# A change to a kernel

A Trainium2 kernel in raw Bass. Each change is traced through the code before it is run; then its result is given, and at the end why.

## The inputs

From the reference program:

~~~python
D_MODEL = 2048
BATCH = 1
SEQ = 256
DEPTH = 2
N_A = DEPTH // 2
N_B = DEPTH - N_A
SSM_WIDTH = D_MODEL
SSM_GROUP = 16
SSM_GROUPS = SSM_WIDTH // SSM_GROUP
SSM_STATE = 64
N_HEADS = 16
N_KV = 4
HPG = N_HEADS // N_KV
HEAD_DIM = D_MODEL // N_HEADS
ATT_WIDTH = N_HEADS * HEAD_DIM
N_BRANCH = 3
CMP_LEN = 32
CMP_STRIDE = 16
SEL_LEN = 64
SEL_TOPK = 16
WINDOW = 512
WIN_QBLOCK = 128
SEL_QCHUNK = 32
SEL_BONUS = 1e3
NEG = -1e30
EPS = 1e-6
DEPTH_2 = 1
GDN_HEADS = 8
GDN_HEAD_DIM = 128
GDN_WIDTH = GDN_HEADS * GDN_HEAD_DIM
GDN_CONV = 4
GDN_CHUNK = 64
MOBA_HEADS = 8
MOBA_HEAD_DIM = 128
MOBA_WIDTH = MOBA_HEADS * MOBA_HEAD_DIM
MOBA_BLOCK = 256
MOBA_TOPK = 3
MOBA_Q_CHUNK = 16
REL_BUCKETS = 32
REL_MAX_DIST = 2048
D_FF = ((8 * D_MODEL // 3 + 255) // 256) * 256
PROJ_SPLITS = (GDN_WIDTH,) * 4 + (GDN_HEADS,) * 2 + (MOBA_WIDTH,) * 3 + (D_MODEL,) * 2
D_PROJ = sum(PROJ_SPLITS)
RMS_EPS = 1e-6
NEG_INF = -1e30
_drawn_inputs = setup_inputs
def setup_inputs(seed=0):
    out = dict(first_inputs(seed))
    for name, value in second_inputs(seed + 1).items():
        if name != "x":
            out[name + "_2"] = value
    return out
def setup_inputs(seed=0):
    import zlib
    import numpy as np
    out = dict(_drawn_inputs(seed))
    spreads = {}
    factors = {'norm_g': 8.0,
     'mod_b': 8.0,
     'ssm_lam_re': 8.0,
     'ssm_b_glu': 8.0,
     'kv_norm_g': 8.0,
     'kv_mod_b': 8.0,
     'cmp_pe': 8.0,
     'cmp_b1': 8.0,
     'cmp_b2': 26.499,
     'q_norm_w_2': 6.084,
     'k_norm_w_2': 5.703}
    for name, (base, spread) in spreads.items():
        noise = np.random.default_rng([zlib.crc32(name.encode()), seed]).standard_normal(out[name].shape)
        drawn = base * np.exp(spread * noise) if base else spread * noise
        out[name] = __import__('jax').numpy.asarray(drawn.astype(out[name].dtype))
    for name, factor in factors.items():
        out[name] = (out[name] * factor).astype(out[name].dtype)
    return out
~~~

## The kernel

This version passes the check below. Parts that the changes do not touch are left out, as marked.

~~~python
import math
from contextlib import ExitStack
import numpy as np
import concourse.bass as bass
import concourse.mybir as mybir
F32 = mybir.dt.float32
ALU = mybir.AluOpType
ACT = mybir.ActivationFunctionType
AX_X = mybir.AxisListType.X
ds = bass.ds
P = 128
T = 256
TT = T // P
D = 2048
KD = D // P
QUARTER = KD // 4
RING = 4
SLOT_COLS = 256
SLOT = KD * SLOT_COLS
# ... lines 20 to 44 left out
CONSTS = [("ident", 128), ("causal", 256), ("cum", 128), ("same", 128), ("decay_neg", 128),
# ... lines 46 to 76 left out
def build(nc, t):
    ctx = ExitStack()
    with ctx:
        def sb(name, shape):
            return ctx.enter_context(nc.sbuf_tensor(name, shape, F32))
        def sem(name):
            return ctx.enter_context(nc.semaphore(name))
        ring = sb("ring", [P, RING, SLOT])
        xT = sb("xT", [P, KD, T])
        hT = sb("hT", [P, KD, T])
        arena = sb("arena", [P, 6 * 4096])
        E = sb("E", [P, 2048])
        W = sb("W", [P, 2048])
# ... lines 90 to 94 left out
        w_gate = sb("w_gate", [P, KD, 48])
        w_beta = sb("w_beta", [P, KD, 16])
# ... lines 97 to 100 left out
        c_act = sb("c_act", [P, KD])
        mod = sb("mod", [P, 128])
        gain = sb("gain", [P, KD])
        rstd = sb("rstd", [P, T])
        small = sb("small", [P, 328])
        bank = [ctx.enter_context(nc.psum_tensor(f"bank{k}", [P, 512], F32)) for k in range(RING)]
# ... lines 107 to 117 left out
        ident = cst("ident")
        def A(k, lo=0, n=512):
            return aux[:, 512 * k + lo:512 * k + lo + n]
# ... lines 121 to 198 left out
        def dense(pe, name, act, kd=KD, ready=None):
# ... lines 200 to 218 left out
        def dense_slot(pe, name, i, k, act, ready=None):
            s = slot_ready(pe, name, i, k)
            w = ring[:, s, :].rearrange("p (j n) -> p j n", n=SLOT_COLS)
            for f in range(2):
                for j in range(KD):
                    if ready and f == 0 and j % QUARTER == 0:
                        pe.wait_ge(ready[0], ready[1] + j // QUARTER + 1)
                    last = nc.tensor.matmul(bank[s][:, T * f:T * f + T], w[:, j, P * f:P * f + P], act[:, j, :],
                                            start=j == 0, stop=j == KD - 1)
            last.then_inc(products, 1)
        def dense_piece(s, act, first, count):
            w = ring[:, s, :].rearrange("p (j n) -> p j n", n=SLOT_COLS)
            for m in range(first, first + count):
                f, j = m // KD, m % KD
                last = nc.tensor.matmul(bank[s][:, T * f:T * f + T], w[:, j, P * f:P * f + P], act[:, j, :],
                                        start=j == 0, stop=j == KD - 1)
            if first + count == 2 * KD:
                last.then_inc(products, 1)
        def dense_rows(pe, name, act):
            def body(i, k):
                s = slot_ready(pe, name, i, k)
                w = ring[:, s, :].rearrange("p (j n) -> p j n", n=SLOT_COLS)
                for f in range(TT):
                    for j in range(KD):
                        last = nc.tensor.matmul(bank[s][:, T * f:T * f + T], act[:, j, P * f:P * f + P], w[:, j, :],
                                                start=j == 0, stop=j == KD - 1)
# ... lines 245 to 249 left out
        def mod_pair(dve, name, i, k):
# ... lines 251 to 255 left out
            for j in range(KD):
# ... lines 257 to 262 left out
                if j < KD - 1:
# ... lines 264 to 287 left out
        def mod_rows(n, out):
            w = ring[:, n % RING, :].rearrange("p (j n) -> p j n", n=SLOT_COLS)
            for a in range(KD // 4):
                for q in range(4):
                    j = 4 * a + q
                    last = nc.tensor.matmul(out[32 * q:32 * q + 32, :], c_act[:, j:j + 1].to_broadcast([P, 32]), w[:, j, :],
                                            start=a == 0, stop=a == KD // 4 - 1)
# ... lines 295 to 325 left out
        def pe_mean_square(pe, sq):
            pe.wait_ge(sq_ready, 1)
            for j in range(KD):
                last = nc.tensor.matmul(A(0, 0, T), ones[:], sq[:, T * j:T * j + T], start=j == 0, stop=j == KD - 1)
            last.then_inc(ms_ready, 1)
        sq_sum = [W[:, 1024:1536], W[:, 1536:2048]]
# ... lines 332 to 355 left out
        def act_residual(act, name, dst, k):
            first, sq, sq_gain = SQUARES[name]
            o = COL["final_g"][0]
            def body(i, k):
                s = product_ready(act, name, i, k)
                at = ds(8 * i + 2 * k, 2)
                to, from_ = dst[:, at, :], bank[s][:].rearrange("p (f n) -> p f n", f=2)
                if name == "out":
                    to = to.rearrange("p f (c s) -> p f s c", s=2)
                    from_ = bank[s][:].rearrange("p (f s c) -> p f s c", f=2, s=2)
                nc.scalar.activation(to, from_, ACT.Copy).then_inc(slot_free[s], 1)
# ... lines 367 to 501 left out
        def late_stream(sp, name, first=0, last=None):
# ... lines 503 to 511 left out
        def late_plain(pe, name, k, act, first=0, count=None, ready=None, rows=False):
# ... lines 513 to 546 left out
        def late_split(pe, name, k, x, t_all, halves, first=0, count=None):
# ... lines 548 to 575 left out
        def late_keep(act, name, k):
            n, m = LBASE[name] + k, SPLIT_INDEX[name, k]
            loop_wait(act, late_first, m + 1)
            nc.scalar.copy(join_keep[n % 2], late_bank(n)[0][:, 0:P]).then_inc(late_kept, 1)
        def late_drain(act, name, k, to, func=ACT.Copy, scale=1.0, rows=False):
            n = LBASE[name] + k
            loop_wait(act, late_done, n + 1)
            nc.scalar.activation(to, late_bank(n)[0][:].rearrange("p (f n) -> p f n", f=2), func,
# ... lines 584 to 612 left out
        def dve_join(dve, name, k, to):
            v, n, m = nc.vector, LBASE[name] + k, SPLIT_INDEX[name, k]
            one, two = late_bank(n)
            dst = to.rearrange("p f n -> p (f n)")
# ... lines 617 to 656 left out
        h_quarters = quarters(hT[:])
        zc_halves = four(B(5), 8)
        o_halves = four(hT[:].rearrange("p j n -> p (j n)"), 8)
        _flat = w_gate[:].rearrange("p j n -> p (j n)")
# ... lines 661 to 664 left out
        bra_halves = four(hT[:].rearrange("p j n -> p (j n)")[:, 0:2048], 4)
        brb_halves = four(hT[:].rearrange("p j n -> p (j n)")[:, 2048:4096], 4)
# ... lines 667 to 677 left out
        def sp_params(sp):
            for dst, src in ((w_gate[:].rearrange("p j n -> p (j n)"), t["w_gate"]),
                             (w_beta[:].rearrange("p j n -> p (j n)"), t["w_beta"]),
# ... lines 681 to 689 left out
        def dve_start(dve):
# ... lines 691 to 693 left out
            nc.vector.reduce_sum(sel[:], ident.rearrange("p (a b) -> p a b", b=32)[:, :, 0], AX_X).then_inc(sel_ready, 1)
            dve.drain().then_inc(x_ready, 1)
        ROW_STAGE = [W[:, SLOT_COLS * k:SLOT_COLS * k + SLOT_COLS] for k in range(2)]
# ... lines 697 to 715 left out
        def act_mod0(act):
            for n in range(COUNT["mod0"]):
# ... lines 718 to 720 left out
                nc.scalar.copy(ROW_STAGE[n % 2], bank[n % 2][:, 0:SLOT_COLS]).then_inc(slot_free[n % RING], 1)
# ... lines 722 to 728 left out
        def dve_norm0(dve):
            nc.vector.scalar_tensor_tensor(gain[:], SC0, 1.0, col("norm_g", 0, 16), ALU.add, ALU.mult)
            x4 = xT[:].rearrange("p j (c s) -> p j s c", s=2)
            h4 = hT[:].rearrange("p j (s c) -> p j s c", s=2)
            r4 = rstd[:].rearrange("p (o c s) -> p o s c", o=1, s=2).to_broadcast([P, QUARTER, 2, P])
            for q in range(4):
# ... lines 735 to 737 left out
                for j in range(QUARTER * q, QUARTER * q + QUARTER):
                    last = nc.vector.tensor_scalar(hT[:, j, :], hT[:, j, :], gain[:, j:j + 1], SH0[:, j:j + 1],
# ... lines 740 to 743 left out
        hflat = hT[:].rearrange("p j n -> p (j n)")
# ... lines 745 to 753 left out
        NSIN = [W[:, 1024 * k:1024 * k + 512] for k in range(2)]
        COS = [W[:, 1024 * k + 512:1024 * k + 1024] for k in range(2)]
        dt, mag, turns, c_re, c_im = (small[:, 64 * k:64 * k + 64] for k in range(5))
        mag2 = dt
        t0, t1, t2, t3, t4, t5, t6, t7 = (W[:, 512 + 64 * k:576 + 64 * k] for k in range(8))
# ... lines 759 to 867 left out
        def pe_transposed(pe, b):
# ... lines 869 to 872 left out
            for m in range(4):
                last = nc.tensor.transpose(bank[2 + b % 2][:, P * m:P * m + P], BB[m][:, at], ident)
# ... lines 875 to 882 left out
        def act_transposed(act, b):
            act.wait_ge(bT_ready, b + 1)
            nc.scalar.copy(BT[:, b, :], bank[2 + b % 2][:]).then_inc(bT_kept, 1)
# ... lines 886 to 913 left out
        def act_ssm(act):
# ... lines 915 to 917 left out
            for b in range(SBLOCKS):
# ... lines 919 to 922 left out
                if b % 2:
                    i, k, n, m, row, turn = z_place(b)
                    s = product_ready(act, "z", i, k)
                    nc.scalar.copy(z_all[:, 2 * m:2 * m + 2, :],
# ... lines 927 to 929 left out
                    nc.scalar.copy(rstd[:], bank[3][:, 0:SLOT_COLS]).then_inc(slot_free[row % RING], 1)
# ... lines 931 to 933 left out
        def pe_ssm(pe):
# ... lines 935 to 965 left out
            for b in range(SBLOCKS):
# ... lines 967 to 973 left out
                dense_piece(n % RING, hT, KD * (b % 2), KD)
# ... lines 975 to 1055 left out
            s_all = tiles(B(2))
            def body(i, k):
                s = product_ready(act, "glu", i, k)
                for f in range(2):
                    at = 2 * k + f
                    o = COL["b_glu"][0] + at
                    last = nc.scalar.activation(s_all[:, ds(8 * i + at, 1), :].rearrange("p a n -> p (a n)"),
                                                bank[s][:, T * f:T * f + T], ACT.Sigmoid,
                                                bias=cols[:, ds(8 * i + o, 1)])
                last.then_inc(slot_free[s], 1)
            steps(act, "glu", body)
        def dve_glu(dve):
            dve_z_bias(dve)
            wait_drained(dve, "glu")
            dve.wait_ge(yz_ready, 1)
            for q in range(4):
                nc.vector.tensor_tensor(B(2, 1024 * q, 1024), B(2, 1024 * q, 1024), B(1, 1024 * q, 1024),
                                        ALU.mult).then_inc(glu_ready, 1)
        def pool_glu(pool):
            pool.wait_ge(y_kept, SBLOCKS)
            pool.wait_ge(z_kept, 1)
            nc.gpsimd.tensor_tensor(B(1), B(1), B(0), ALU.mult).then_inc(yz_ready, 1)
        KC, VC, KS, KW = (B(4, 1024 * k, 1024) for k in range(4))
        v_row = E[:].rearrange("p (b t n) -> p b t n", b=2, t=TT)
        cmp_in = [[B(5, 2048 * k + 1024 * h, 1024) for h in range(2)] for k in range(2)]
        q_all = tiles(B(0))
        zn = arena[:, 4096:4 * 4096].rearrange("p (j n) -> p j n", n=T)
        hid = W[:, 0:120].rearrange("p (k n) -> p k n", k=2)
        kcT = W[:, 128:188]
        vcr = W[0:NCMP, 256:768]
        gates = small[:, 0:96].rearrange("p (t n) -> p t n", t=TT)
        qg = B(5, 0, 1024).rearrange("p (h n) -> p h n", h=4)
        vg = W[:, 1024:1536].rearrange("p (b t n) -> p b t n", b=2, t=TT)
        vcg = W[0:NCMP, 1536:1664]
        SS, PP, PT = B(5, 1024, 1024), B(5, 2048, 1024), B(5, 3072, 1024)
        mx, rc = small[:, 96:100], small[:, 100:104]
        cmp_ready = sem("cmp_ready")
        hid_ready = sem("hid_ready")
        hid_act = sem("hid_act")
        cmp_out = sem("cmp_out")
# ... lines 1096 to 1101 stand in the diff
        s_shifted = sem("s_shifted")
        e_ready = sem("e_ready")
        p_ready = sem("p_ready")
        pT_ready = sem("pT_ready")
        pT_kept = sem("pT_kept")
        o_ready = sem("o_ready")
        o_used = sem("o_used")
        att_ready = sem("att_ready")
        def dve_norm1(dve):
            dve_rstd(dve, 1)
            dve_modulated(dve, tiles(B(0)), col("kv_norm_g"), KSC, KSH)
            dve_mods(dve, "kv")
            dve_modulated(dve, hT[:], col("norm_g", 16, 16), SC1, SH1)
        def act_kv(act):
            drain_to(act, "kv", tiles(B(4)))
            def body(i, k):
                s = product_ready(act, "kvrow", i, k)
                nc.scalar.copy(v_row[:, k // 2, :, SLOT_COLS * (k % 2):SLOT_COLS * (k % 2) + SLOT_COLS],
                               bank[s][:].rearrange("p (t n) -> p t n", t=TT)).then_inc(slot_free[s], 1)
            steps(act, "kvrow", body)
        def dve_cmp_in(dve):
            wait_drained(dve, "kv")
            for k, src in ((0, KC), (1, VC)):
                for h in range(2):
                    pe_ = col("pe", 32 * k + 16 * h, 16)
                    last = nc.vector.tensor_tensor(cmp_in[k][h].rearrange("p (a l) -> p a l", l=16),
                                                   src.rearrange("p (a l) -> p a l", l=16), rep(pe_, 64), ALU.add)
            last.then_inc(cmp_ready, 1)
        def pe_cmp(pe):
            pe.wait_ge(cmp_ready, 1)
            for k in range(2):
                s = slot_ready(pe, "cmp", 0, k)
                for l in range(CMP_LEN):
                    x = cmp_in[k][l // 16].rearrange("p (h a l) -> p h a l", h=KV, l=16)
                    x = x[:, :, l // 16:l // 16 + NCMP, l % 16]
                    last = nc.tensor.matmul(bank[s][:, 0:60].rearrange("p (h a) -> p h a", h=KV),
                                            ring[:, s, P * l:P * l + P], x, start=l == 0, stop=l == CMP_LEN - 1)
                last.then_inc(products, 1)
            pe.wait_ge(hid_act, 2)
            nc.tensor.matmul(A(1, 0, 60), cmp_w2[:, 0, :], hid[:, 0, :], start=True, stop=True)
            for h in range(KV):
                last = nc.tensor.matmul(A(2)[0:NCMP, P * h:P * h + P], hid[:, 1, NCMP * h:NCMP * h + NCMP],
                                        cmp_w2[:, 1, :], start=True, stop=True)
            last.then_inc(cmp_out, 1)
        def act_cmp(act):
            for k in range(2):
                s = product_ready(act, "cmp", 0, k)
                nc.scalar.activation(hid[:, k, :], bank[s][:, 0:60], ACT.Gelu_apprx_tanh,
                                     bias=col("cmp_b1", k, 1)).then_inc(hid_act, 1)
                act.wait_ge(hid_act, k + 1)
                act.nop().then_inc(slot_free[s], 1)
            act.wait_ge(cmp_out, 1)
            nc.scalar.activation(kcT, A(1, 0, 60), ACT.Identity, bias=col("cmp_b2", 0, 1)).then_inc(kc_kept, 1)
        def dve_cmp(dve):
            dve.wait_ge(cmp_out, 1)
            nc.vector.tensor_tensor(vcr.rearrange("p (h d) -> p h d", h=KV),
# ... lines 1158 to 1168 stand in the diff
        def two_tiles(x, s):
# ... lines 1170 to 1178 stand in the diff
            for s in range(LCOUNT["zc"]):
                dve_last_sum(dve, "zc", s)
                if s + 1 < LCOUNT["zc"]:
                    dve_sums(dve, "zc", s + 1)
                dve_join(dve, "zc", s, two_tiles(zn, s))
        UNITS = [("cmp", 0), ("cmp", 1), (0, 0), (0, 1), (1, 0), (1, 1)]
        ATT = len(UNITS)
        FILL0, FILL = 10, [(12, 4), (12, 4), (18, 4), (22, 4), (16, 4), (18, 0)]
        ENDS = {}
        _done = FILL0
        for _u, _pieces in enumerate(FILL):
            for _place, _count in enumerate(_pieces):
                for _slot in range(_done // (2 * KD), (_done + _count) // (2 * KD)):
                    ENDS[_slot] = (_u, _place)
                _done += _count
        def act_attend(act):
            def gate_drain(g, u, place):
                for k in range(4):
                    if ENDS[k] == (u, place):
                        at = 4 * g + HEADS * (1 + k // 2) + 2 * (k % 2)
                        late_drain(act, "zs", 4 * g + k, zn[:, at:at + 2, :], ACT.Silu)
            act.drain()
            act.wait_ge(vc_kept, 1)
            for g in range(KV):
                loop_wait(act, o_used, ATT * g + 1)
                nc.scalar.copy(qg, q_all[:, ds(4 * g, 4), :])
                for b in range(2):
                    nc.scalar.copy(vg[:, b], v_row[:, b, :, ds(P * g, P)])
                nc.scalar.copy(vcg, vcr[:, ds(P * g, P)]).then_inc(group_staged, 1)
                for u, (b, f) in enumerate(UNITS):
                    nk = NCMP if b == "cmp" else P * (f + 1)
                    act.wait_ge(s_shifted, ATT * g + u + 1)
                    nc.scalar.activation(PP[:, 0:4 * nk], SS[:, 0:4 * nk], ACT.Exp).then_inc(e_ready, 1)
                    gate_drain(g, u, 0)
                    act.wait_ge(pT_ready, ATT * g + u + 1)
                    if b == "cmp":
                        last = nc.scalar.copy(PT[0:NCMP, 0:512], A(2)[0:NCMP])
                    else:
                        last = nc.scalar.copy(PT[:, 0:512 * (f + 1)], aux[:, 1024:1024 + 512 * (f + 1)])
                    last.then_inc(pT_kept, 1)
                    gate_drain(g, u, 1)
        def pe_attend(pe):
            pe.wait_ge(kc_kept, 1)
            for g in range(KV):
# ... lines 1223 to 1232 left out
                def fill(done, count):
                    while count:
                        k, first = done // (2 * KD), done % (2 * KD)
                        n = min(count, 2 * KD - first)
                        late_plain(pe, "zs", 4 * g + k, hT, first, n)
# ... lines 1238 to 1242 left out
                for u, (b, f) in enumerate(UNITS):
# ... lines 1244 to 1248 left out
                    if b == "cmp":
                        for h in range(HPG):
                            last = nc.tensor.transpose(A(2)[0:NCMP, P * h:P * h + P], PP[:, nk * h:nk * h + nk], ident)
                    else:
                        for kt in range(f + 1):
                            for h in range(HPG):
                                at = nk * h + P * kt
                                last = nc.tensor.transpose(A(2 + kt, P * h, P), PP[:, at:at + P], ident)
# ... lines 1257 to 1269 left out
        def dve_attend(dve):
# ... lines 1271 to 1274 left out
            for g in range(KV):
# ... lines 1276 to 1278 left out
                def shifted(u):
# ... lines 1280 to 1285 left out
                    v.reduce_max(mx, s3, AX_X)
                    dve.drain()
                    v.tensor_tensor(s3, s3, bc(mx, s3.shape[2]), ALU.subtract).then_inc(s_shifted, 1)
                def weights(u):
# ... lines 1290 to 1293 left out
                    v.reduce_sum(rc, p3, AX_X)
# ... lines 1295 to 1309 left out
                    br = 0 if b == "cmp" else b + 1
                    if br and f == 0:
                        n = LBASE["zs"] + 4 * g + 2 * br - 1
                        wait_out(dve, n - 1)
                        wait_out(dve, n)
                    dve.wait_ge(o_ready, ATT * g + u + 1)
                    z = zn[:, ds(4 * g + HEADS * br, 4), P * f:P * f + P]
                    v.tensor_tensor(z, z, A(2).rearrange("p (h n) -> p h n", h=4), ALU.mult).then_inc(o_used, 1)
                for br in (1, 2):
                    dve.drain()
                    z = zn[:, ds(4 * g, 4), :]
                    v.tensor_tensor(z, z, zn[:, ds(4 * g + HEADS * br, 4), :], ALU.add)
            dve.drain().then_inc(att_ready, 1)
        raw = [tiles(B(0, 1024 * k, 1024)) for k in range(2)]
        squares = [B(0, 2048 + 1024 * k, 1024) for k in range(2)]
        roots = [B(1, 1024 * k, 1024) for k in range(2)]
        conv = arena[:, 2 * 4096:2 * 4096 + 6144].rearrange("p (j n) -> p j n", n=T)
        za = tiles(B(1, 2048, 2048))
        qk = conv[:, 0:16, :]
        lg = small[:, 0:32].rearrange("p (t n) -> p t n", t=TT)
        beta, gdec, gcum, glast, ebeta, edec = (small[:, 32 + 16 * k:48 + 16 * k].rearrange("p (t h) -> p t h", t=TT)
                                                for k in range(6))
        sp_a, sp_b = (small[:, 128 + 16 * k:144 + 16 * k].rearrange("p (t h) -> p t h", t=TT) for k in range(2))
        ea = small[:, 160:168]
        egl = small[:, 168:200]
        Gb, betab = B(5, 0, 2048), B(5, 2048, 2048)
        decay = Gb
        wide = [B(4, 0, 2048), B(4, 2048, 2048)]
        EGb = B(3, 2048, 2048)
        at_all = B(4, 0, 2048).rearrange("p (h t n) -> p h t n", h=GH, t=TT)
        o_all = tiles(B(4, 2048, 2048))
        st = [B(3, 2048 + 256 * k, 256) for k in range(8)]
        kh, vh = st[1], st[2]
        LT = E[:, 0:1024].rearrange("p (h t n) -> p h t n", h=GH, t=TT)
        Tsol = E[:, 1024:2048].rearrange("p (c n) -> p c n", c=16)
        Lsys = B(5).rearrange("p (j i) -> p j i", i=CH)
        tmp_solve = W[:, 0:1024]
        red = W[:, 1024:1040]
        conv_ready = sem("conv_ready")
        hsq_ready = sem("hsq_ready")
# ... lines 1350 to 1355 stand in the diff
        dec_in = sem("dec_in")
        dec_log = sem("dec_log")
        wide_ready = sem("wide_ready")
        cum_ready = sem("cum_ready")
        cum_kept = sem("cum_kept")
        bcast_ready = sem("bcast_ready")
        bcast_kept = sem("bcast_kept")
        edec_in = sem("edec_in")
        edec_ready = sem("edec_ready")
        edec_done = sem("edec_done")
        kk_ready = sem("kk_ready")
        diff_ready = sem("diff_ready")
        decay_ready = sem("decay_ready")
        head_done = sem("head_done")
        L_out = sem("L_out")
        L_in = sem("L_in")
        T_solved = sem("T_solved")
        T_out = sem("T_out")
        T_in = sem("T_in")
        h2_staged = sem("h2_staged")
        rows_ready = sem("rows_ready")
        rows_kept = sem("rows_kept")
        w_ready = sem("w_ready")
        w_kept = sem("w_kept")
        vnew_ready = sem("vnew_ready")
        vnew_kept = sem("vnew_kept")
        step_ready = sem("step_ready")
        S_ready = sem("S_ready")
        oh_kept = sem("oh_kept")
        ya_ready = sem("ya_ready")
        rstd2 = W[:, 0:T]
        ms2_ready = sem("ms2_ready")
        def dve_final0(dve):
            v = nc.vector
            dve_rstd(dve, 2)
            v.tensor_tensor(rstd2, rstd[:], rstd[:], ALU.mult)
            v.tensor_tensor(gain[:], col("final_g"), col("mix_g"), ALU.mult)
            dve.drain()
            v.tensor_tensor(rstd2, rstd2, A(1, 0, T), ALU.mult)
            dve.drain().then_inc(ms2_ready, 1)
            dve.wait_ge(std_ready, 4)
            v.reciprocal(rstd2, rstd2)
            dve.drain()
            v.tensor_tensor(rstd2, rstd2, rstd[:], ALU.mult)
# ... lines 1400 to 1414 stand in the diff
            act.wait_ge(lg_kept, 1)
            nc.scalar.activation(beta, lg[:, :, 0:8], ACT.Sigmoid).then_inc(beta_ready, 1)
            act.wait_ge(dec_in, 1)
            nc.scalar.activation(sp_b, sp_b, ACT.Exp, scale=-1.0)
            nc.scalar.activation(ea, gdn_rows[:, 0:8], ACT.Exp)
            act.drain()
            nc.scalar.activation(sp_b, sp_b, ACT.Ln, bias=1.0).then_inc(dec_log, 1)
        def act_raw(act, s):
            if s >= 4:
                act.wait_ge(conv_ready, s // 2 - 1)
            late_drain(act, "gdn", s, raw[s // 2 % 2][:, 2 * (s % 2):2 * (s % 2) + 2, :])
        def dve_conv(dve, it):
            v = nc.vector
            n = LBASE["gdn"] + 2 * it + 1
            wait_out(dve, n - 1)
            wait_out(dve, n)
            cw = col("conv_w").rearrange("p (j k) -> p j k", k=4)
            x = raw[it % 2]
            for k in range(4):
                v.tensor_scalar(conv[:, 4 * it + k, :], x[:, k, :], cw[:, 4 * it + k, 3:4], None, ALU.mult)
            for tap in range(3):
                back = 3 - tap
                dve.drain()
                for k in range(4):
                    to = conv[:, 4 * it + k, back:T]
                    v.scalar_tensor_tensor(to, x[:, k, 0:T - back], cw[:, 4 * it + k, tap:tap + 1], to, ALU.mult, ALU.add)
            dve.drain().then_inc(conv_ready, 1)
        def act_conv(act, it):
            act.wait_ge(conv_ready, it + 1)
            x = conv[:, 4 * it:4 * it + 4, :]
            last = nc.scalar.activation(x, x, ACT.Silu)
            if it < 4:
                act.drain()
                if it >= 2:
                    act.wait_ge(hms_ready, 2 * it - 2)
                last = nc.scalar.activation(tiles(squares[it % 2]), x, ACT.Square)
                last.then_inc(hsq_ready, 1)
            else:
                last.then_inc(v_ready, 1)
# ... lines 1454 to 1505 left out
        def pe_beta_wide(pe, k):
# ... lines 1507 to 1509 left out
            for h in range(GH):
                for f in range(TT):
                    at = P * (GH * f + h)
                    last = nc.tensor.matmul(aux[:, T * h + P * f:T * h + P * f + P], wide[k][:, at:at + P],
                                            ident if k else cst("cum"), start=True, stop=True)
            last.then_inc(bcast_ready, 1)
        def act_beta_cum(act):
            act.wait_ge(cum_ready, 1)
            nc.scalar.copy(gcum.rearrange("p t h -> p (t h)"), A(0, 0, 16))
            nc.scalar.copy(glast.rearrange("p t h -> p (t h)"), A(0, 16, 16)).then_inc(cum_kept, 1)
        def act_beta_wide(act, k):
            act.wait_ge(bcast_ready, k + 1)
            nc.scalar.copy(betab if k else Gb, aux[:]).then_inc(bcast_kept, 1)
# ... lines 1523 to 1541 left out
        def dve_decay(dve):
# ... lines 1543 to 1549 left out
            for c in range(2):
# ... lines 1551 to 1553 left out
                to = LT[r].rearrange("p h t n -> p (h t) n")
                v.tensor_tensor(to, own(decay), own(betab), ALU.mult)
            dve.drain()
            for c in range(2):
                r = slice(CH * c, CH * c + CH)
                to = LT[r].rearrange("p h t n -> p (h t) n")
                v.tensor_tensor(to, to, rep(cst("strict")[r], GH * TT), ALU.mult)
# ... lines 1561 to 1608 left out
        def dve_solve(dve):
            v = nc.vector
            dve.wait_ge(L_in, 16 * 5)
            for q in range(CH // 8):
                J = 8 * (q + 1)
                tmp = tmp_solve[:, 0:16 * J].rearrange("p (c j) -> p c j", c=16)
                with dve.Fori(8 * q, 8 * q + 8) as i:
# ... lines 1616 to 1618 left out
                    v.reduce_sum(red, tmp, AX_X)
# ... lines 1620 to 1624 left out
        TT_h, AT_h = W[:, 512:768], W[:, 1216:1472]
        kdec = W[:, 0:512]
        S_, VN = W[:, 1472:1600], W[:, 1600:1728]
        egl_h = W[:, 1728:1732]
        scal = W[:, 1732:1738]
# ... lines 1630 to 1634 left out
        def act_scan(act):
            def body(h):
                loop_wait(act, oh_kept, h + 1)
                nc.scalar.copy(kh.rearrange("p (o n) -> p o n", o=1), conv[:, ds(8 + h, 1), :])
                nc.scalar.copy(vh.rearrange("p (o n) -> p o n", o=1), conv[:, ds(16 + h, 1), :])
                for c in range(2):
                    r = slice(CH * c, CH * c + CH)
                    nc.scalar.copy(TT_h[r].rearrange("p (o t n) -> p o t n", o=1, t=TT)[:, :, :, CH * c:CH * c + CH],
                                   LT[r, ds(h, 1), :, :])
                nc.scalar.copy(AT_h.rearrange("p (o t n) -> p o t n", o=1, t=TT), at_all[:, ds(h, 1), :, :])
                nc.scalar.copy(egl_h, egl[:, ds(4 * h, 4)])
                for m, x in enumerate((ebeta, edec, beta)):
                    last = nc.scalar.copy(scal[:, 2 * m:2 * m + 2].rearrange("p (t o) -> p t o", o=1), x[:, :, ds(h, 1)])
# ... lines 1648 to 1650 left out
                for c in range(NCH):
                    r = slice(CH * (c % 2), CH * (c % 2) + CH)
                    act.wait_ge(vnew_ready, NCH * h + c + 1)
                    nc.scalar.copy(VN[r], A(2, 0, P)[r]).then_inc(vnew_kept, 1)
# ... lines 1655 to 1661 left out
                nc.scalar.copy(o_all[:, ds(h, 1), :], o_bank.rearrange("p (o n) -> p o n", o=1)).then_inc(oh_kept, 1)
# ... lines 1663 to 1669 left out
        def pe_scan(pe):
            def body(h):
                done = 0
                def fill(plain, split):
# ... lines 1674 to 1676 left out
                    else:
                        late_plain(pe, "ga", h, hT, done, plain)
# ... lines 1679 to 1681 left out
                for f in range(TT):
                    r = slice(P * f, P * f + P)
                    nc.tensor.transpose(A(0, P * f, P), kh[:, r], ident)
                    last = nc.tensor.transpose(A(0, 256 + P * f, P), vh[:, r], ident)
# ... lines 1686 to 1716 left out
        def dve_scan(dve):
            v = nc.vector
            v.nop().then_inc(oh_kept, 1)
            v.memset(W[:, 0:768], 0.0)
# ... lines 1721 to 1757 left out
        norm_rows = W[:, 0:1536]
# ... lines 1759 to 1835 left out
        mSS, mPP, mPT = W[:, 0:1024], W[:, 1024:2048], E[:, 0:1024]
# ... lines 1837 to 1852 left out
        def act_bias(act):
            act.wait_ge(rel_ready, 1)
            nc.scalar.copy(by_dist, A(3)[0:GH]).then_inc(rel_kept, 1)
# ... lines 1856 to 1871 left out
        def act_moba(act):
            for u, (g, f) in enumerate(MB):
# ... lines 1874 to 1877 left out
                nc.scalar.copy(mPT[:, 0:512 * (f + 1)], aux[:, 1024:1024 + 512 * (f + 1)]).then_inc(pT_kept, 1)
# ... lines 1879 to 1882 left out
        def pe_moba(pe):
# ... lines 1884 to 1886 left out
            for u, (g, f) in enumerate(MB):
# ... lines 1888 to 1897 left out
                for kt in range(f + 1):
                    for h in range(4):
                        at = nk * h + P * kt
                        last = nc.tensor.transpose(A(2 + kt, P * h, P), mPP[:, at:at + P], ident)
# ... lines 1902 to 1910 left out
        def dve_moba(dve):
            v = nc.vector
            for u, (g, f) in enumerate(MB):
# ... lines 1914 to 1918 left out
                v.reduce_max(mx, scores, AX_X)
# ... lines 1920 to 1922 left out
                v.reduce_sum(rc, p3, AX_X)
# ... lines 1924 to 1946 left out
        def dve_mix(dve):
# ... lines 1948 to 1950 left out
            for name, s in MIXES:
# ... lines 1952 to 1963 left out
                gate, to = (ga, x) if name == "bra" else (gb, y)
# ... lines 1965 to 1968 left out
                if s in SPLIT[name]:
                    dve_join(dve, name, s, two_tiles(to, s))
                    v.tensor_tensor(two_tiles(to, s), two_tiles(to, s), two_tiles(gate, s), ALU.mult)
                else:
                    dve.wait_ge(late_done, n + 1)
                    v.tensor_tensor(two_tiles(to, s), late_bank(n)[0][:].rearrange("p (f n) -> p f n", f=2),
# ... lines 1975 to 1980 left out
        HALF = KD // 2
# ... lines 1982 to 1986 left out
        combo = [[late_spare[:, 1024 * q:1024 * q + 1024] for q in range(4)],
                 [x[:, 1024 * q:1024 * q + 1024] for x in (E, W) for q in range(2)]]
# ... lines 1989 to 1997 left out
        f_flat = w_gate[:].rearrange("p j n -> p (j n)")
        f_up, f_two = f_flat[:, 0:512], f_flat[:, 512:640]
        f_keep = [w_beta[:].rearrange("p j n -> p (j n)"), rstd[:]]
# ... lines 2001 to 2045 left out
        def pe_ffn(pe):
            for n in range(PLAIN):
                pe.wait_ge(f_in[n], 16)
                w = ffn_slot[n].rearrange("p (j n) -> p j n", n=SLOT_COLS)
                for f in range(2):
                    for j in range(KD):
                        if n == 0 and f == 0 and j % QUARTER == 0:
                            pe.wait_ge(h_ready, 16 + j // QUARTER + 1)
                        last = nc.tensor.matmul(bank[2 * n][:, T * f:T * f + T], w[:, j, P * f:P * f + P], hT[:, j, :],
                                                start=j == 0, stop=j == KD - 1)
# ... lines 2056 to 2075 left out
        def act_keep(act, pair, firsts, done):
            loop_wait(act, f_first, firsts)
            nc.scalar.copy(f_keep[pair][:, 0:P], bank[2 * pair][:, 0:P]).then_inc(f_kept, 1)
            loop_wait(act, f_done, done)
            nc.scalar.copy(f_keep[pair][:, P:2 * P], bank[2 * pair + 1][:, 0:P]).then_inc(f_kept, 1)
        def act_ffn(act):
# ... lines 2082 to 2085 left out
            nc.scalar.copy(f_up, bank[2][:]).then_inc(f_act, 1)
# ... lines 2087 to 2184 left out
            for name in ("u", "z", "glu"):
                stream_mixed(sp, name, tiles_of(name), mod_tiles)
            sp.wait_ge(y_kept, SBLOCKS)
            sp.dma_start(xT[:], t["xT"]).then_inc(x_again, 16)
            for name in ("out", "kv"):
                stream_mixed(sp, name, tiles_of(name), mod_tiles)
            stream(sp, "kvrow", tiles_of("kvrow"))
            stream(sp, "cmp", tiles_of("cmp"))
            stream_mixed(sp, "q", tiles_of("q"), mod_tiles)
            for name in ("zc", "zs", "o", "gdn", "za"):
                late_stream(sp, name)
            sp_solve(sp)
            for name in ("qb", "kb", "vb"):
                late_stream(sp, name)
            sp_solved(sp)
            for name in ("ga", "gb"):
                late_stream(sp, name)
            sp_bias(sp)
            for name in ("gb2", "bra", "brb", "out2"):
                late_stream(sp, name)
            sp_ffn(sp)
            for q in range(4):
                at = slice(QUARTER * q, QUARTER * q + QUARTER)
                sp.wait_ge(x_ready, 1 + 3 * 8 + QUARTER // 2 * (q + 1))
                sp.dma_start(t["out"][:, at, :], xT[:, at, :]).then_inc(stored, 16)
            sp.wait_ge(stored, 16 * 4)
        @block.tensor
        def _(pe):
            pe_mean_square(pe, B(2))
            pe_mod0(pe)
            dense(pe, "u", hT, ready=(h_ready, 0))
            pe_ssm(pe)
            pe.wait_ge(y_kept, SBLOCKS)
            dense(pe, "glu", u_all)
            pe.wait_ge(glu_ready, 4)
            pe_residual(pe, "out", tiles(B(2)))
            dense(pe, "kv", tiles(B(0)), ready=(h_ready, 4))
            dense_rows(pe, "kvrow", tiles(B(0)))
            pe_cmp(pe)
            dense(pe, "q", hT, ready=(h_ready, 8))
# ... lines 2225 to 2237 stand in the diff
                if s == 4:
                    pe_beta_wide(pe, 1)
                if s == 5:
                    pe.wait_ge(bcast_kept, 2)
                    pe_qk_squares(pe, 0)
                    pe_qk_squares(pe, 1)
                if s == 7:
                    pe_qk_squares(pe, 2)
                if s == 8:
                    pe_qk_squares(pe, 3)
                if s == 9:
                    pe.wait_ge(hms_kept, 8)
                    pe_heads(pe, range(0, 4))
                if s == 10:
                    pe_heads(pe, range(4, 6))
                if s == 11:
                    pe_heads(pe, range(6, 8))
            for name in ("za", "qb", "kb", "vb"):
                for s in range(LCOUNT[name]):
                    late_plain(pe, name, s, hT, rows=name == "vb")
            pe_scan(pe)
            for s in range(LCOUNT["gb"]):
                first = 0
                if s == 3:
                    late_split(pe, "gb", s, h_quarters, h_halves, (H_H, H_H3), 0, 28)
                    pe_norm_wide(pe, 0)
                    first = 28
                late_split(pe, "gb", s, h_quarters, h_halves, (H_H, H_H3), first, 56 - first)
                if s == 0:
                    pe_norm_sums(pe)
                    pe_bias(pe)
                elif s < 3:
                    pe_norm_wide(pe, s)
            pe_moba(pe)
            pe.wait_ge(ya_ready, 1)
            pe.wait_ge(o_used, MB0 + len(MB) + 1)
            pe_mix(pe)
            pe.wait_ge(mix_ready, 1)
            pe_late_residual(pe, "out2", tiles(B(0)), o_halves, OUT2_H)
            pe_ffn(pe)
        @block.scalar
        def _(act):
            act_start(act)
            act_ssm_params(act)
            act_mean_square(act, B(2))
            act_mod0(act)
            act_trig(act, 0)
            drain_to(act, "u", u_all)
            act_ssm(act)
            act_glu(act)
            act_residual(act, "out", tiles(B(3)), 1)
# ... lines 2289 to 2301 stand in the diff
                    act_conv(act, 0)
                if s == 3:
                    act_beta_cum(act)
                    act_beta_wide(act, 0)
                if s == 4:
                    act_beta_wide(act, 1)
                    act_beta_exps(act)
                    act_conv(act, 1)
                    act_decay(act)
                if s == 5:
                    act_qk_roots(act, 0)
                    act_qk_roots(act, 1)
                if s == 6:
                    act_conv(act, 2)
                if s == 7:
                    act_qk_roots(act, 2)
                    act_conv(act, 3)
                if s == 8:
                    act_qk_roots(act, 3)
            act_conv(act, 4)
            act_conv(act, 5)
            for s in range(LCOUNT["za"]):
                late_drain(act, "za", s, two_tiles(za, s), ACT.Silu)
            act_qkb(act)
            act_scan(act)
            act_norms(act)
            act_bias(act)
            for s in range(1, LCOUNT["gb"]):
                late_keep(act, "gb", s)
                late_act(act, "gb", s - 1, two_tiles(gb_all, s - 1), ACT.Sigmoid)
            late_act(act, "gb", 3, two_tiles(gb_all, 3), ACT.Sigmoid)
            act_moba(act)
            act_mix(act)
            act_late_residual(act, "out2", tiles(B(2)), 3)
            act_ffn(act)
        @block.gpsimd
        def _(pool):
            pool_ssm(pool)
            pool_glu(pool)
            pool_squares(pool, "out")
            pool_squares(pool, "o")
            pool_squares(pool, "out2")
        @block.vector
        def _(dve):
            dve_start(dve)
            dve_ssm_params(dve)
            dve.wait_ge(c_ready, 1)
            dve_ssm_matrices(dve)
            dve_rstd(dve, 0)
            dve_k0(dve)
            dve_mod0_bias(dve)
            dve_norm0(dve)
            dve_turns(dve, 0)
            dve_mods(dve, "u")
            dve_ssm(dve)
            dve_mods(dve, "glu")
            dve_glu(dve)
            dve.wait_ge(x_again, 16)
            dve_residual(dve, "out", tiles(B(3)), GT0)
            dve_norm1(dve)
            dve_cmp_in(dve)
            dve_cmp(dve)
            dve_mods(dve, "q")
            dve_zc(dve)
# ... lines 2366 to 2371 stand in the diff
            dve_beta_sums(dve)
            dve_decay(dve)
            dve_conv(dve, 2)
            dve_qk(dve, 0)
            dve_qk(dve, 1)
            dve_conv(dve, 3)
            dve_qk(dve, 2)
            dve_qk(dve, 3)
            dve_heads(dve)
            dve_conv(dve, 4)
            dve_conv(dve, 5)
            dve_solve(dve)
            dve_scan(dve)
            dve_norms(dve)
            dve_qkb(dve)
            dve_moba(dve)
            dve_mix(dve)
            dve_late_residual(dve, "out2", tiles(B(0)), o_halves, tiles(B(2)), None)
            dve_ffn_start(dve)
            dve_rstd(dve, 4)
            dve_modulated(dve, hT[:], col("ffn_g"), None, None)
            dve_ffn(dve)
def constants():
    i = np.arange(P)
    con = {
        "ident": np.eye(P),
        "causal": np.concatenate([np.zeros((P, P)), np.where(i[None, :] <= i[:, None], 0, NEG)], 1),
        "cum": (i[:, None] // CH == i[None, :] // CH) & (i[:, None] <= i[None, :]),
        "same": i[:, None] // CH == i[None, :] // CH,
        "decay_neg": np.where((i[:, None] // CH == i[None, :] // CH) & (i[:, None] <= i[None, :]), 0, NEG),
        "strict": i[:, None] % CH < np.arange(CH)[None, :],
    }
    tok = np.arange(TT)[None, :, None] * P + i[:, None, None]
    seen = (np.arange(NCMP) * CMP_STRIDE + CMP_LEN - 1)[None, None, :] <= tok
    con["cmp_neg"] = np.where(seen, 0, NEG).reshape(P, -1)
    con["cmp_one"] = seen.reshape(P, -1)
    flips = np.concatenate([con["ident"][::-1], con["causal"][::-1, P:]], 1).astype(np.float32)
    con["iota"] = np.broadcast_to(np.arange(T), (P, T))
    con = np.concatenate([np.asarray(con[n], np.float32) for n, _ in CONSTS], 1)
    eye = np.zeros((P, 16, CH), np.float32)
# ... lines 2412 to 2443 left out
def lay_out(x):
# ... lines 2445 to 2469 left out
    def rows(w):
        return w.reshape(KD, P, -1).swapaxes(0, 1).reshape(P, -1)
    out = {
        "cols": np.concatenate([packed[n] for n, _ in COLS], 1), "con": con, "eye": eye, "onehot": onehot, "flips": flips,
        "xT": x["x"][0].T.reshape(KD, P, T).swapaxes(0, 1),
        "w_gate": rows(w_qg[:, D:D + 48]), "w_beta": rows(w_in[:, 4096:4112]),
# ... lines 2476 to 2485 left out
def program(nc, arrays):
    t = {n: nc.dram_tensor("in_" + n, a.shape, F32, kind="ExternalInput").ap() for n, a in arrays.items()}
    t |= {n: nc.dram_tensor(n, s, F32, kind="Internal").ap() for n, s in SCRATCH.items()}
    t["out"] = nc.dram_tensor("out_0", (P, KD, T), F32, kind="ExternalOutput").ap()
# ... lines 2490 to 2499 left out
~~~

## The check

Each version is built for the chip and then run in the instruction-level simulator with its race detector on. The run must end, and the outputs must be finite and agree with the reference within bounds. A version can fail by a data race, a semaphore race, a deadlock, NaN or inf, wrong values, a read of memory that it has not written, or a refusal by the build. The simulator fills memory that was never written with NaN and refuses most reads of bytes that still belong to an earlier tile.

## Change 1, to the kernel above

~~~diff
--- before.py
+++ after.py
@@ -1096,6 +1096,11 @@
         kc_kept = sem("kc_kept")
         vc_kept = sem("vc_kept")
         gates_ready = sem("gates_ready")
+        gates_summed = sem("gates_summed")
+        gates_raw = sem("gates_raw")
+        folds_ready = sem("folds_ready")
+        gate_fold, gate_rows = W[:, 1920:1984], W[:, 1664:1920]
+        beta_fold, beta_rows = W[:, 1536:1568], W[:, 1280:1536]
         gates_kept = sem("gates_kept")
         group_staged = sem("group_staged")
         s_ready = sem("s_ready")
@@ -1158,11 +1163,23 @@
                                     A(2)[0:NCMP].rearrange("p (h d) -> p h d", h=KV),
                                     rep(cmp_b2r, KV), ALU.add).then_inc(vc_kept, 1)
         def pe_gates(pe):
+            for j in range(KD // 2):
+                for q in range(4):
+                    k, first = j + KD // 2 * (q // 2), 16 * (q % 2)
+                    last = nc.tensor.matmul(A(3, T, T)[32 * q:32 * q + 32, :], w_gate[:, k, first:first + 32], hT[:, k, :],
+                                            start=j == 0, stop=j == KD // 2 - 1)
+            last.then_inc(gates_summed, 1)
+        def pe_gates_fold(pe):
+            pe.wait_ge(folds_ready, 1)
+            pe.wait_ge(gates_raw, 1)
             for f in range(TT):
-                for j in range(KD):
-                    last = nc.tensor.matmul(A(3, 48 * f, 48), hT[:, j, P * f:P * f + P], w_gate[:, j, :],
-                                            start=j == 0, stop=j == KD - 1)
+                for at, first, n in ((0, 0, 16), (16, 32, 32)):
+                    last = nc.tensor.matmul(A(3, 48 * f + at, n), gate_rows[:, P * f:P * f + P], gate_fold[:, first:first + n],
+                                            start=True, stop=True)
             last.then_inc(gates_ready, 1)
+        def act_gates_raw(act):
+            act.wait_ge(gates_summed, 1)
+            nc.scalar.copy(gate_rows, A(3, T, T)).then_inc(gates_raw, 1)
         def act_gates(act):
             act.wait_ge(gates_ready, 1)
             nc.scalar.activation(small[:, 0:96], A(3, 0, 96), ACT.Sigmoid).then_inc(gates_kept, 1)
@@ -1170,9 +1187,12 @@
             return x[:, 2 * s:2 * s + 2, :]
         def act_zc(act):
             for s in range(LCOUNT["zc"]):
+                if s == 1:
+                    act_gates(act)
                 late_keep(act, "zc", s)
                 late_act(act, "zc", s, two_tiles(zn, s), ACT.Silu)
         def dve_zc(dve):
+            nc.vector.tensor_tensor(gate_fold, ident[:, 0:64], ident[:, 64:128], ALU.add).then_inc(folds_ready, 1)
             dve_half_sums(dve, h_quarters, zc_halves)
             dve.drain().then_inc(halves_ready, 1)
             dve_sums(dve, "zc", 0)
@@ -1350,6 +1370,8 @@
         hms_ready = sem("hms_ready")
         hms_kept = sem("hms_kept")
         qk_ready = sem("qk_ready")
+        lg_summed = sem("lg_summed")
+        lg_raw = sem("lg_raw")
         lg_ready = sem("lg_ready")
         lg_kept = sem("lg_kept")
         beta_ready = sem("beta_ready")
@@ -1400,15 +1422,34 @@
             dve.drain()
             dve_modulated(dve, hT[:], gain[:], None, None, rstd2)
             dve_modulated(dve, xT[:], col("final_g"), None, None, signal=False)
+        def dve_fold_beta(dve):
+            v = nc.vector
+            v.tensor_tensor(beta_fold[:, 0:16], ident[:, 0:16], ident[:, 32:48], ALU.add)
+            v.tensor_tensor(beta_fold[:, 16:32], ident[:, 64:80], ident[:, 112:128], ALU.add)
+            dve.drain()
+            v.tensor_tensor(beta_fold[:, 0:16], beta_fold[:, 0:16], beta_fold[:, 16:32], ALU.add).then_inc(folds_ready, 1)
         def act_final0(act):
             act.wait_ge(ms2_ready, 1)
             nc.scalar.activation(rstd2, rstd2, ACT.Sqrt, scale=1.0 / D, bias=eps[:]).then_inc(std_ready, 1)
         def pe_beta(pe):
+            flat = w_beta[:].rearrange("p j n -> p (j n)")
+            for j in range(KD // 4):
+                for q in range(4):
+                    k = 4 * j + q
+                    first = 16 * k - (16 if q == 3 else 0)
+                    last = nc.tensor.matmul(A(3, T, T)[32 * q:32 * q + 32, :], flat[:, first:first + 32], hT[:, k, :],
+                                            start=j == 0, stop=j == KD // 4 - 1)
+            last.then_inc(lg_summed, 1)
+        def pe_beta_fold(pe):
+            pe.wait_ge(folds_ready, 2)
+            pe.wait_ge(lg_raw, 1)
             for f in range(TT):
-                for j in range(KD):
-                    last = nc.tensor.matmul(A(3, 16 * f, 16), hT[:, j, P * f:P * f + P], w_beta[:, j, :],
-                                            start=j == 0, stop=j == KD - 1)
+                last = nc.tensor.matmul(A(3, 16 * f, 16), beta_rows[:, P * f:P * f + P], beta_fold[:, 0:16],
+                                        start=True, stop=True)
             last.then_inc(lg_ready, 1)
+        def act_beta_raw(act):
+            act.wait_ge(lg_summed, 1)
+            nc.scalar.copy(beta_rows, A(3, T, T)).then_inc(lg_raw, 1)
         def act_beta(act):
             act.wait_ge(lg_ready, 1)
             nc.scalar.copy(small[:, 0:32], A(3, 0, 32)).then_inc(lg_kept, 1)
@@ -2225,13 +2266,17 @@
             pe_gates(pe)
             for s in range(LCOUNT["zc"]):
                 late_split(pe, "zc", s, h_quarters, zc_halves, (ZC_H, ZC_H))
+                if s == 0:
+                    pe_gates_fold(pe)
             pe_attend(pe)
             pe.wait_ge(att_ready, 1)
             pe_late_residual(pe, "o", tiles(B(1)), o_halves, O_H)
             for s in range(LCOUNT["gdn"]):
                 late_plain(pe, "gdn", s, hT, ready=(h_ready, 12) if s == 0 else None)
+                if s == 0:
+                    pe_beta(pe)
                 if s == 1:
-                    pe_beta(pe)
+                    pe_beta_fold(pe)
                 if s == 3:
                     pe_beta_cum(pe)
                     pe_beta_wide(pe, 0)
@@ -2289,13 +2334,15 @@
             act_kv(act)
             act_cmp(act)
             drain_to(act, "q", q_all, ACT.Copy, SCALE)
-            act_gates(act)
+            act_gates_raw(act)
             act_zc(act)
             act_attend(act)
             act_late_residual(act, "o", tiles(B(2)), 2)
             act_final0(act)
             for s in range(LCOUNT["gdn"]):
                 act_raw(act, s)
+                if s == 0:
+                    act_beta_raw(act)
                 if s == 1:
                     act_beta(act)
                 if s == 2:
@@ -2366,6 +2413,7 @@
             dve_attend(dve)
             dve_late_residual(dve, "o", tiles(B(1)), o_halves, tiles(B(2)), GT1)
             dve_final0(dve)
+            dve_fold_beta(dve)
             dve_conv(dve, 0)
             dve_beta(dve)
             dve_conv(dve, 1)
~~~

### Trace

1. The hunks in order.
   - Sems: adds `gates_summed`, `gates_raw`, `folds_ready`. W views: `gate_fold` 1920:1984, `gate_rows` 1664:1920, `beta_fold` 1536:1568, `beta_rows` 1280:1536.
   - `pe_gates`: four 32-row column groups into `A(3, T, T)`. `pe_gates_fold` writes `A(3, 0..95)`. `act_gates_raw` copies PSUM to `gate_rows`.
   - `act_zc`: `act_gates` moves to s == 1. `dve_zc` builds `gate_fold` first.
   - Sems `lg_summed`, `lg_raw`. `dve_fold_beta`, a new `pe_beta`, `pe_beta_fold` and `act_beta_raw`.
   - PE: gates fold after zc 0; `pe_beta` after gdn 0; `pe_beta_fold` after gdn 1.
   - ACT: `act_gates_raw` before zc; `act_beta_raw` after raw 0. DVE: `dve_fold_beta` after `dve_final0`.

2. Gate sum indices. `k, first = j + 8 * (q // 2), 16 * (q % 2)`. At j=0: q=0 takes chunk 0 columns 0..31; q=1 chunk 0 columns 16..47; q=2 chunk 8 columns 0..31; q=3 chunk 8 columns 16..47. At j=4 the chunks are 4 and 12, at j=7 they are 7 and 15. All 16 chunks are covered, and the widest slice ends at 48, the row width. Rows 0-31 hold gates 0..31 of the lower half, rows 32-63 gates 16..47 of it, and rows 64-127 repeat this for the upper half.

3. Gate fold. `ident[:, 0:64] + ident[:, 64:128]` makes column c pick rows c and c+64. Pair (0, 0, 16) gives gates 0..15. Pair (16, 32, 32) takes columns 32..63, rows 32..63 plus 96..127, which are gates 16..47. The output is `[128 tokens, n]` at 48f+at: f=0 fills 0..95's first 48 columns, f=1 the rest. `act_gates` reads 0..95 in the old layout.

4. Do the four interleaved `start` groups destroy each other's partial sums? They share bank `A(3)`. The Trainium skill's PSUM page says `first_mm` clears the 2 KiB bank only on the 32-partition quadrants written. Each q writes its own quadrant, 32q to 32q+31, and starts once at j=0. They stay independent. In the fold, every matmul is a single `start=True, stop=True` onto fresh columns; clearing bits leaves the data of earlier columns.

5. Is the shape legal? Stationary `[128, 32]`, moving `[128, 256]`, output `[32, 256]` at partition 0, 32, 64 or 96; `mod_rows` has the same form. Output columns 256..511 of bank 3 end exactly at the bank edge. The folds have K=128, M=128 and all-fp32 operands. The DVE adds have all operands starting at partition 0. Nothing here is refused.

6. Bank collisions on `A(3)` for the gates. PE increments `gates_summed` on its last matmul, and matmuls complete in program order. ACT copies after it, and PE waits `gates_raw` before writing the bank again. ACT then reads 0..95 after `gates_ready`, now during PE's zc 1. Would zc 1 touch `A(3)`? `late_bank` is left out; in the old order, the gates in bank 3 were likewise read while PE was free to run zc 0. The four `bank` tensors exist beside aux. The next printed writer of `A(3)` is the transpose into `A(2 + kt)` in `pe_attend`, whose PP comes from ACT's Exp, issued after `act_gates` on ACT.

7. Deadlock around zc. ACT: raw, then `late_keep` and `late_act` of zc 0, then a wait on `gates_ready`. PE: zc 0, then `folds_ready` 1 (DVE's first act in `dve_zc`) and `gates_raw` 1 (ACT before zc). Neither depends on ACT's s == 1 work. DVE's `dve_zc` is unaltered after its first line. `gates_ready` is incremented before PE starts zc 1, so ACT's wait cannot need zc 1. This order resolves.

8. `w_gate` is reused through `_flat` (lines 661 to 664 left out). Could ACT's `late_keep` overwrite it too early? Formerly ACT had waited `gates_ready` first. Now it has waited `gates_summed`, which follows the last read of `w_gate`; the fold reads only `gate_rows` and `gate_fold`. The protection carries over.

9. W bytes at the gates. Live views: `hid` 0:120, `kcT` 128:188, `vcr` 256:768, `vg` 1024:1536, `vcg` 1536:1664. `gate_rows` begins at 1664 and ends at 1920, where `gate_fold` begins. They overlap `COS[1]`, 1536:2048, from the SSM part, and `sq_sum[1]`, 1536:2048, which only the later "o" residual uses after that. DVE has passed `cmp_out` in `dve_cmp`, and its own reads of `COS[1]` precede that. ACT's write follows `gates_summed`. Is `join_keep`, whose definition is unseen, in 1664:1920? The "o" residual uses W 1024:2048 for its squares and the late keeps as well, which makes that unlikely; the line is left out.

10. Beta sum indices. `k = 4j + q`, flat `w_beta` of 256 columns. q=0,1,2 start at 16k, so the wanted rows are 0:16, 32:48, 64:80. q=3 starts at 16k-16, so its wanted rows are 112:128. Last trip j=3: k=12,13,14 start at 192, 208, 224; k=15 starts at 224 and ends at 256, in bounds. The other 16 rows per group are finite and unused. The fold adds `ident` 0:16, 32:48, 64:80, 112:128: exact match. The drain separates the two partial writes from the add that reads both.

11. Order for beta. `pe_beta` follows `late_plain` gdn 0 with `ready=(h_ready, 12)`, so hT is complete. `lg_summed` → ACT copy → `lg_raw` → fold → `lg_ready` → `act_beta`. ACT's raw 0 needs only gdn 0; ACT's s == 1 needs gdn 1 and the fold, in PE order. `folds_ready` reaches 2 after `dve_final0`, which needs `act_final0`, placed before the gdn loop on ACT. No cycle. Both increments come from DVE in order, and value 2 cannot be met by anything else.

12. W bytes for beta. `beta_rows` and `beta_fold` overlap `sq_sum` and `vg`/`vcg`. PE's `lg_summed` follows all PE reads of them. For `beta_fold`, `dve_final0` reads `A(1, 0, T)` from the square sums and waits `std_ready` 4, so that product already exists. `rstd2` is 0:256. `red` (1024:1040) and `AT_h`/`S_` (1216:1600) are written later, in solve and scan, after ACT has seen `lg_ready`. `A(3)` is next written by `pe_beta_wide` after the cum chain that depends on `lg_kept`.

13. Five more semaphores; the total cannot be formed from printed lines, and growth is small.

14. Weighing: arithmetic, quadrants and waits all agree. The riskiest new access is ACT's write of `gate_rows` into W 1664:1920 and its PSUM source in bank 3; `act.wait_ge(gates_summed, 1)` and PE's `gates_raw` wait close it. What remains is unseen W or `A(3)` use. The forecast is a pass.

Verdict before the run: it passes the check (chance of passing: 86 in 100).

### Result

The version passed the check. It also gave the right result on a Trainium2 chip.

## Why change 1 passed

A near version failed with a data race:

~~~text
RaceCondition: Single-core race (core 0)
WRITE(W) without proper synchronization with prior op WRITE(W) which is DVE instruction #1143, but this WRITE is only synchronized with DVE instructions through #1122.
Prior Instruction I-14928 : DVE Memset out=[dt.float32@W_set+1280:[[2048, 128], [1, 256]]] mode=Const constant=0 
Current Instruction I-11755 : ACT TensorCopy wait:S[lg_summed]>=1 out=[dt.float32@W_set+1280:[[2048, 16], [1, 256]]] in=[dt.float32@aux_set+1792:[[2048, 16], [1, 256]]] 
~~~

From that version to this one (the hunks that bear on the fault; 2 others are left out):

~~~diff
--- before.py
+++ after.py
@@ -1426,15 +1424,19 @@
             dve_modulated(dve, xT[:], col("final_g"), None, None, signal=False)
         def dve_fold_beta(dve):
-            nc.vector.memset(beta_rows, 0.0)
-            dve.drain()
-            fold_into(beta_fold, 4).then_inc(folds_ready, 1)
+            v = nc.vector
+            v.tensor_tensor(beta_fold[:, 0:16], ident[:, 0:16], ident[:, 32:48], ALU.add)
+            v.tensor_tensor(beta_fold[:, 16:32], ident[:, 64:80], ident[:, 112:128], ALU.add)
+            dve.drain()
+            v.tensor_tensor(beta_fold[:, 0:16], beta_fold[:, 0:16], beta_fold[:, 16:32], ALU.add).then_inc(folds_ready, 1)
         def act_final0(act):
             act.wait_ge(ms2_ready, 1)
             nc.scalar.activation(rstd2, rstd2, ACT.Sqrt, scale=1.0 / D, bias=eps[:]).then_inc(std_ready, 1)
         def pe_beta(pe):
+            flat = w_beta[:].rearrange("p j n -> p (j n)")
             for j in range(KD // 4):
                 for q in range(4):
                     k = 4 * j + q
-                    last = nc.tensor.matmul(A(3, T, T)[32 * q:32 * q + 16, :], w_beta[:, k, :], hT[:, k, :],
+                    first = 16 * k - (16 if q == 3 else 0)
+                    last = nc.tensor.matmul(A(3, T, T)[32 * q:32 * q + 32, :], flat[:, first:first + 32], hT[:, k, :],
                                             start=j == 0, stop=j == KD // 4 - 1)
             last.then_inc(lg_summed, 1)
@@ -1448,7 +1450,5 @@
         def act_beta_raw(act):
             act.wait_ge(lg_summed, 1)
-            for q in range(4):
-                last = nc.scalar.copy(beta_rows[32 * q:32 * q + 16], A(3, T, T)[32 * q:32 * q + 16])
-            last.then_inc(lg_raw, 1)
+            nc.scalar.copy(beta_rows, A(3, T, T)).then_inc(lg_raw, 1)
         def act_beta(act):
             act.wait_ge(lg_ready, 1)
~~~

The place most easily broken is `beta_rows`, the left operand of the beta fold. That matmul contracts all 128 partitions, so all 128 rows must be written, and written in order.

In the near version each group produced 16 of its 32 rows, and ACT copied only those. The gaps were cleared by `nc.vector.memset(beta_rows, 0.0)` on DVE. ACT's copy waited only for `lg_summed`, which PE raises with no dependence on that memset. The message names this pair: DVE Memset I-14928 at W+1280 and ACT TensorCopy I-11755 with `wait:S[lg_summed]>=1`. ACT was synchronised with DVE through #1122, while the memset is #1143. A late memset could erase copied rows.

Here `flat[:, first:first + 32]` fills all 32 rows of each group, and `nc.scalar.copy(beta_rows, A(3, T, T))` writes all 128 partitions. No memset is needed, so the unordered DVE write is gone. DVE now writes only `beta_fold`, 1536:1568, which PE reads behind `pe.wait_ge(folds_ready, 2)`. The extra rows are finite and meet zeros in the fold. For q=3 the start moves back 16, so k=15 reads 224:256, in bounds.

The deciding rule comes from the message: two writes to the same bytes on different engines need a synchronisation path. The Trainium skill's big-picture page likewise says engines meet only through semaphores.

The trace in hindsight. The forecast was right. Steps 10 to 12 decided it: the 32-column slices, the chain `lg_summed` to `lg_raw` to the fold, and the W ranges. Step 12 considered PE's earlier reads and later writers of W; it did not say outright that ACT is the only printed writer of `beta_rows` in this phase, which is the point the near version's message turns on. Step 9 rested on a guess about `join_keep`, and step 6 on the left-out `late_bank`; the clean run settles both doubts for the simulator, and the chip run gave the right result.

To carry over. When a partial result is staged for a matmul over all 128 partitions, check who writes the unused rows: a clearing write on another engine to bytes that the copy also writes must be ordered before the copy, and none is needed if the copy itself covers every row with finite data.
